# Moving the stick-breaking branch's accumulation into `merged` from the vector engine to the Pool engine, between weight-panel splits

A Trainium2 kernel in raw Bass, reviewed for correctness before it was run.

## The reference

~~~python
import math
import jax, jax.numpy as jnp
from jax import lax
import numpy as np
D_MODEL = 1024
BATCH = 1
SEQ = 1024
DEPTH = 1
HEAD_DIM = 64
NSA_HEADS = 4
NSA_KV_HEADS = 1
NSA_GROUP = NSA_HEADS // NSA_KV_HEADS
CMP_BLOCK = 32
CMP_STRIDE = 16
SEL_BLOCK = 32
SEL_TOPK = 4
WINDOW = 512
FORCE_SCORE = 1.0e4
S5_WIDTH = 256
S5_GROUP = 16
S5_GROUPS = S5_WIDTH // S5_GROUP
S5_STATE = 64
SB_HEADS = 4
D_FF = 2048
CONV_WIDTH = 3
Q_BLOCK = 128
NORM_EPS = 1e-6
NEG_INF = -1e30
N_BRANCHES = 3
NSA_Q = NSA_HEADS * HEAD_DIM
NSA_KV = NSA_KV_HEADS * HEAD_DIM
SB_WIDTH = SB_HEADS * HEAD_DIM
OFF_NSA_Q = 0
OFF_CMP = OFF_NSA_Q + NSA_Q
OFF_SEL = OFF_CMP + 2 * NSA_KV
OFF_WIN = OFF_SEL + 2 * NSA_KV
OFF_NSA_G = OFF_WIN + 2 * NSA_KV
OFF_S5 = OFF_NSA_G + NSA_HEADS * 3
OFF_SB = OFF_S5 + S5_WIDTH
OFF_MG = OFF_SB + 3 * SB_WIDTH
IN_COLS = OFF_MG + N_BRANCHES * D_MODEL
kernel_name = 'hybrid_nsa_s5_stickbreak_convffn'
def rms_norm(x, gain):
    xf = x.astype(jnp.float32)
    y = xf * lax.rsqrt(jnp.mean(xf * xf, axis=-1, keepdims=True) + NORM_EPS)
    return (y * gain.astype(jnp.float32)).astype(x.dtype)
def alibi_slopes(n):
    return jnp.asarray(2.0 ** (-8.0 * np.arange(1, n + 1) / n), dtype=jnp.float32)
def split_heads(a, n):
    return a.reshape(a.shape[0], a.shape[1], n, HEAD_DIM)
def nsa_mixer(q, kc, vc, ks, vs, kw, vw, gate_logits, q_gain, k_gain, cmp_pe, cmp_wk, cmp_wv):
    B, L = q.shape[0], q.shape[1]
    f32 = jnp.float32
    scale = HEAD_DIM ** -0.5
    q = rms_norm(q, q_gain).reshape(B, L, NSA_KV_HEADS, NSA_GROUP, HEAD_DIM)
    slopes = alibi_slopes(NSA_HEADS).reshape(NSA_KV_HEADS, NSA_GROUP)
    n_cmp = (L - CMP_BLOCK) // CMP_STRIDE + 1
    cmp_start = jnp.arange(n_cmp) * CMP_STRIDE
    cmp_idx = cmp_start[:, None] + jnp.arange(CMP_BLOCK)[None, :]
    pe = cmp_pe[:, None, :]
    k_blocks = kc[:, cmp_idx] + pe
    v_blocks = vc[:, cmp_idx] + pe
    k_cmp = rms_norm(jnp.einsum('bnlhd,hlde->bnhe', k_blocks, cmp_wk), k_gain[0])
    v_cmp = jnp.einsum('bnlhd,hlde->bnhe', v_blocks, cmp_wv)
    cmp_end = cmp_start + CMP_BLOCK - 1
    n_sel = L // SEL_BLOCK
    top_k = min(SEL_TOPK, n_sel)
    ks = rms_norm(ks, k_gain[1])
    ks_blk = ks.reshape(B, n_sel, SEL_BLOCK, NSA_KV_HEADS, HEAD_DIM).transpose(0, 3, 1, 2, 4)
    vs_blk = vs.reshape(B, n_sel, SEL_BLOCK, NSA_KV_HEADS, HEAD_DIM).transpose(0, 3, 1, 2, 4)
    sel_start = jnp.arange(n_sel) * SEL_BLOCK
    sel_ids = jnp.arange(n_sel)
    overlap = jnp.clip(jnp.minimum(cmp_start[:, None] + CMP_BLOCK, sel_start[None, :] + SEL_BLOCK)
                       - jnp.maximum(cmp_start[:, None], sel_start[None, :]), 0).astype(f32) / CMP_BLOCK
    kw = rms_norm(kw, k_gain[2])
    kw_pad = jnp.pad(kw, ((0, 0), (WINDOW, 0), (0, 0), (0, 0)))
    vw_pad = jnp.pad(vw, ((0, 0), (WINDOW, 0), (0, 0), (0, 0)))
    gates = jax.nn.sigmoid(gate_logits.astype(f32)).reshape(B, L, NSA_KV_HEADS, NSA_GROUP, 3)
    bi = jnp.arange(B)[:, None, None, None]
    hi = jnp.arange(NSA_KV_HEADS)[None, :, None, None]
    def block(n):
        t0 = n * Q_BLOCK
        qb = lax.dynamic_slice_in_dim(q, t0, Q_BLOCK, axis=1)
        t = t0 + jnp.arange(Q_BLOCK)
        s = jnp.einsum('bqhgd,bnhd->bhgqn', qb, k_cmp).astype(f32) * scale
        dist = t[:, None] - cmp_end[None, :]
        ok = dist >= 0
        s = jnp.where(ok, s - slopes[:, :, None, None] * dist.astype(f32), NEG_INF)
        p_cmp = jax.nn.softmax(s, axis=-1) * ok
        o_cmp = jnp.einsum('bhgqn,bnhd->bqhgd', p_cmp.astype(v_cmp.dtype), v_cmp)
        imp = jnp.einsum('bhgqn,ns->bhqs', p_cmp, overlap)
        cur = t // SEL_BLOCK
        ok_sel = sel_start[None, :] <= t[:, None]
        forced = (sel_ids[None, :] == 0) | (sel_ids[None, :] == cur[:, None])
        score = jnp.where(ok_sel, jnp.where(forced, FORCE_SCORE, imp), -1.0)
        _, idx = lax.top_k(score, top_k)
        k_sel = ks_blk[bi, hi, idx]
        v_sel = vs_blk[bi, hi, idx]
        pos = idx[..., None] * SEL_BLOCK + jnp.arange(SEL_BLOCK)
        dist = t[None, None, :, None, None] - pos
        ok = (dist >= 0)[:, :, None]
        s = jnp.einsum('bqhgd,bhqkld->bhgqkl', qb, k_sel).astype(f32) * scale
        s = jnp.where(ok, s - slopes[None, :, :, None, None, None] * dist[:, :, None].astype(f32), NEG_INF)
        p = jax.nn.softmax(s, axis=(-2, -1))
        o_sel = jnp.einsum('bhgqkl,bhqkld->bqhgd', p.astype(v_sel.dtype), v_sel)
        kb = lax.dynamic_slice_in_dim(kw_pad, t0, WINDOW + Q_BLOCK, axis=1)
        vb = lax.dynamic_slice_in_dim(vw_pad, t0, WINDOW + Q_BLOCK, axis=1)
        kpos = t0 - WINDOW + jnp.arange(WINDOW + Q_BLOCK)
        dist = t[:, None] - kpos[None, :]
        ok = (dist >= 0) & (dist < WINDOW) & (kpos[None, :] >= 0)
        s = jnp.einsum('bqhgd,bkhd->bhgqk', qb, kb).astype(f32) * scale
        s = jnp.where(ok, s - slopes[:, :, None, None] * dist.astype(f32), NEG_INF)
        p = jax.nn.softmax(s, axis=-1)
        o_win = jnp.einsum('bhgqk,bkhd->bqhgd', p.astype(vb.dtype), vb)
        g = lax.dynamic_slice_in_dim(gates, t0, Q_BLOCK, axis=1)
        o = g[..., 0:1] * o_cmp + g[..., 1:2] * o_sel + g[..., 2:3] * o_win
        return o.astype(q.dtype)
    out = lax.map(block, jnp.arange(L // Q_BLOCK))
    return jnp.moveaxis(out, 0, 1).reshape(B, L, NSA_Q)
def s5_mixer(u, a_re, a_im, log_dt, b_re, b_im, c_re, c_im, d_skip, w_glu):
    B, L = u.shape[0], u.shape[1]
    f32 = jnp.float32
    ug = u.astype(f32).reshape(B, L, S5_GROUPS, S5_GROUP)
    dt = jnp.exp(log_dt.astype(f32))[:, None]
    A = lax.complex(a_re.astype(f32), a_im.astype(f32))
    A_bar = jnp.exp(dt * A)
    B_c = lax.complex(b_re.astype(f32), b_im.astype(f32))
    B_bar = ((A_bar - 1.0) / A)[..., None] * B_c
    C_c = lax.complex(c_re.astype(f32), c_im.astype(f32))
    bu = jnp.einsum('blgc,gpc->blgp', ug.astype(B_bar.dtype), B_bar)
    def combine(e1, e2):
        a1, b1 = e1
        a2, b2 = e2
        return a1 * a2, a2 * b1 + b2
    a_seq = jnp.broadcast_to(A_bar, (1, L, S5_GROUPS, S5_STATE))
    _, states = lax.associative_scan(combine, (a_seq, bu), axis=1)
    y = jnp.real(jnp.einsum('blgp,gcp->blgc', states, C_c)) + d_skip.astype(f32) * ug
    y = jax.nn.gelu(y.reshape(B, L, S5_WIDTH)).astype(u.dtype)
    return y * jax.nn.sigmoid(y @ w_glu)
def stick_breaking_mixer(q, k, v):
    B, L = q.shape[0], q.shape[1]
    f32 = jnp.float32
    q = q * jnp.asarray(HEAD_DIM ** -0.5, q.dtype)
    upper = (jnp.arange(Q_BLOCK)[:, None] >= jnp.arange(Q_BLOCK)[None, :]).astype(f32)
    outs = []
    for n in range(L // Q_BLOCK):
        nk = n + 1
        t0 = n * Q_BLOCK
        qb = q[:, t0:t0 + Q_BLOCK]
        kp = k[:, :nk * Q_BLOCK]
        vp = v[:, :nk * Q_BLOCK]
        t = t0 + jnp.arange(Q_BLOCK)
        causal = jnp.arange(nk * Q_BLOCK)[None, :] < t[:, None]
        z = jnp.einsum('bqhd,bshd->bhqs', qb, kp).astype(f32)
        log_keep = jnp.where(causal, jax.nn.log_sigmoid(-z), 0.0)
        r_in = jnp.einsum('bhqmj,js->bhqms',
                          log_keep.reshape(B, SB_HEADS, Q_BLOCK, nk, Q_BLOCK), upper)
        tot = r_in[..., 0]
        later = lax.cumsum(tot, axis=3, reverse=True) - tot
        r = (r_in + later[..., None]).reshape(B, SB_HEADS, Q_BLOCK, nk * Q_BLOCK)
        weight = jnp.where(causal, jnp.exp(jnp.minimum(z + r, 0.0)), 0.0)
        outs.append(jnp.einsum('bhqs,bshd->bqhd', weight.astype(v.dtype), vp))
    return jnp.concatenate(outs, axis=1).reshape(B, L, SB_WIDTH)
def conv_ffn(h, w_up, conv_w, conv_b, w_down):
    u = h @ w_up
    c = u.shape[-1]
    u = lax.conv_general_dilated(u, conv_w[:, None, :].astype(u.dtype), window_strides=(1,),
                                 padding=[(CONV_WIDTH - 1, 0)], dimension_numbers=('NWC', 'WIO', 'NWC'),
                                 feature_group_count=c) + conv_b
    gate, val = jnp.split(u, 2, axis=-1)
    return (jax.nn.gelu(gate) * val) @ w_down
def setup_inputs(seed: int = 0) -> dict:
    key = jax.random.key(seed)
    ks = jax.random.split(key, 32)
    f32 = jnp.float32
    def nrm(k, shape, scale):
        return jax.random.normal(k, shape, f32) * scale
    hd = HEAD_DIM
    return {
        'x': nrm(ks[0], (BATCH, SEQ, D_MODEL), 1.0),
        'norm_mix': 1.0 + nrm(ks[1], (DEPTH, D_MODEL), 0.05),
        'w_in': nrm(ks[2], (DEPTH, D_MODEL, IN_COLS), D_MODEL ** -0.5),
        'nsa_q_gain': 1.0 + nrm(ks[3], (DEPTH, hd), 0.05),
        'nsa_k_gain': 1.0 + nrm(ks[4], (DEPTH, 3, hd), 0.05),
        'cmp_pe': nrm(ks[5], (DEPTH, CMP_BLOCK, hd), 0.1),
        'cmp_wk': nrm(ks[6], (DEPTH, NSA_KV_HEADS, CMP_BLOCK, hd, hd), (CMP_BLOCK * hd) ** -0.5),
        'cmp_wv': nrm(ks[7], (DEPTH, NSA_KV_HEADS, CMP_BLOCK, hd, hd), (CMP_BLOCK * hd) ** -0.5),
        's5_a_re': -0.5 + nrm(ks[8], (DEPTH, S5_GROUPS, S5_STATE), 0.01),
        's5_a_im': math.pi * jnp.arange(S5_STATE, dtype=f32) + nrm(ks[9], (DEPTH, S5_GROUPS, S5_STATE), 0.01),
        's5_log_dt': jax.random.uniform(ks[10], (DEPTH, S5_GROUPS), f32, math.log(1e-3), math.log(1e-1)),
        's5_b_re': nrm(ks[11], (DEPTH, S5_GROUPS, S5_STATE, S5_GROUP), (2 * S5_GROUP) ** -0.5),
        's5_b_im': nrm(ks[12], (DEPTH, S5_GROUPS, S5_STATE, S5_GROUP), (2 * S5_GROUP) ** -0.5),
        's5_c_re': nrm(ks[13], (DEPTH, S5_GROUPS, S5_GROUP, S5_STATE), S5_STATE ** -0.5),
        's5_c_im': nrm(ks[14], (DEPTH, S5_GROUPS, S5_GROUP, S5_STATE), S5_STATE ** -0.5),
        's5_d': nrm(ks[15], (DEPTH, S5_GROUPS, S5_GROUP), 1.0),
        's5_w_glu': nrm(ks[16], (DEPTH, S5_WIDTH, S5_WIDTH), S5_WIDTH ** -0.5),
        'w_br_nsa': nrm(ks[17], (DEPTH, NSA_Q, D_MODEL), NSA_Q ** -0.5),
        'w_br_s5': nrm(ks[18], (DEPTH, S5_WIDTH, D_MODEL), S5_WIDTH ** -0.5),
        'w_br_sb': nrm(ks[19], (DEPTH, SB_WIDTH, D_MODEL), SB_WIDTH ** -0.5),
        'w_out': nrm(ks[20], (DEPTH, D_MODEL, D_MODEL), D_MODEL ** -0.5),
        'norm_ffn': 1.0 + nrm(ks[21], (DEPTH, D_MODEL), 0.05),
        'w_up': nrm(ks[22], (DEPTH, D_MODEL, 2 * D_FF), D_MODEL ** -0.5),
        'conv_w': nrm(ks[23], (DEPTH, CONV_WIDTH, 2 * D_FF), CONV_WIDTH ** -0.5),
        'conv_b': nrm(ks[24], (DEPTH, 2 * D_FF), 0.02),
        'w_down': nrm(ks[25], (DEPTH, D_FF, D_MODEL), D_FF ** -0.5),
    }
def reference(x, norm_mix, w_in, nsa_q_gain, nsa_k_gain, cmp_pe, cmp_wk, cmp_wv,
              s5_a_re, s5_a_im, s5_log_dt, s5_b_re, s5_b_im, s5_c_re, s5_c_im, s5_d, s5_w_glu,
              w_br_nsa, w_br_s5, w_br_sb, w_out, norm_ffn, w_up, conv_w, conv_b, w_down):
    B, L, _ = x.shape
    for i in range(DEPTH):
        h = rms_norm(x, norm_mix[i])
        proj = h @ w_in[i]
        q_a = split_heads(proj[..., OFF_NSA_Q:OFF_NSA_Q + NSA_Q], NSA_HEADS)
        kc = split_heads(proj[..., OFF_CMP:OFF_CMP + NSA_KV], NSA_KV_HEADS)
        vc = split_heads(proj[..., OFF_CMP + NSA_KV:OFF_SEL], NSA_KV_HEADS)
        ks_ = split_heads(proj[..., OFF_SEL:OFF_SEL + NSA_KV], NSA_KV_HEADS)
        vs_ = split_heads(proj[..., OFF_SEL + NSA_KV:OFF_WIN], NSA_KV_HEADS)
        kw = split_heads(proj[..., OFF_WIN:OFF_WIN + NSA_KV], NSA_KV_HEADS)
        vw = split_heads(proj[..., OFF_WIN + NSA_KV:OFF_NSA_G], NSA_KV_HEADS)
        nsa_gates = proj[..., OFF_NSA_G:OFF_S5]
        u_s5 = proj[..., OFF_S5:OFF_SB]
        q_c = split_heads(proj[..., OFF_SB:OFF_SB + SB_WIDTH], SB_HEADS)
        k_c = split_heads(proj[..., OFF_SB + SB_WIDTH:OFF_SB + 2 * SB_WIDTH], SB_HEADS)
        v_c = split_heads(proj[..., OFF_SB + 2 * SB_WIDTH:OFF_MG], SB_HEADS)
        merge_g = jax.nn.sigmoid(proj[..., OFF_MG:].reshape(B, L, N_BRANCHES, D_MODEL))
        o_a = nsa_mixer(q_a, kc, vc, ks_, vs_, kw, vw, nsa_gates, nsa_q_gain[i], nsa_k_gain[i],
                        cmp_pe[i], cmp_wk[i], cmp_wv[i])
        o_b = s5_mixer(u_s5, s5_a_re[i], s5_a_im[i], s5_log_dt[i], s5_b_re[i], s5_b_im[i],
                       s5_c_re[i], s5_c_im[i], s5_d[i], s5_w_glu[i])
        o_c = stick_breaking_mixer(q_c, k_c, v_c)
        merged = (merge_g[:, :, 0] * (o_a @ w_br_nsa[i])
                  + merge_g[:, :, 1] * (o_b @ w_br_s5[i])
                  + merge_g[:, :, 2] * (o_c @ w_br_sb[i]))
        x = x + merged @ w_out[i]
        x = x + conv_ffn(rms_norm(x, norm_ffn[i]), w_up[i], conv_w[i], conv_b[i], w_down[i])
    return x
_drawn_inputs = setup_inputs
def setup_inputs(seed=0):
    import zlib
    import numpy as np
    out = dict(_drawn_inputs(seed))
    spreads = {}
    factors = {'nsa_q_gain': 6.822,
     'nsa_k_gain': 8.0,
     's5_a_re': 64.0,
     's5_a_im': 26.36,
     's5_log_dt': 26.888,
     's5_b_re': 36.832,
     's5_b_im': 37.144,
     's5_c_re': 37.144,
     's5_c_im': 37.256,
     'conv_b': 3.85}
    for name, (base, spread) in spreads.items():
        noise = np.random.default_rng([zlib.crc32(name.encode()), seed]).standard_normal(out[name].shape)
        drawn = base * np.exp(spread * noise) if base else spread * noise
        out[name] = __import__('jax').numpy.asarray(drawn.astype(out[name].dtype))
    for name, factor in factors.items():
        out[name] = (out[name] * factor).astype(out[name].dtype)
    return out
~~~

## The kernel before

This version passed the check below.

Parts that the change does not touch are left out, as marked.

~~~python
from contextlib import ExitStack
import concourse.bass as bass
from concourse import mybir
F32 = mybir.dt.float32
F32R = mybir.dt.float32r
BF16 = mybir.dt.bfloat16
I32 = mybir.dt.int32
ALU = mybir.AluOpType
ACT = mybir.ActivationFunctionType
AX = mybir.AxisListType
P = 128
D = 1024
L = 1024
KC = D // P
TB = L // P
HALF = 512
HD = 64
NH = 4
N_CMP = (L - 32) // 16 + 1
N_SEL = L // 32
TOPK = 4
FF = 2048
S5_CHUNK = 8
EPS = 1e-6
NEG = -1e30
FORCE = 1e4
SLOPES = [2.0 ** (-8.0 * (h + 1) / NH) for h in range(NH)]
SCALE = HD ** -0.5
GELU = ACT.Gelu_apprx_tanh
TWO_PI = 6.283185307179586
PI_A = 6.28125
PI_B = 0.0019350051879882812
PI_C = 3.0199159819567e-07
MAGIC = 12582912.0
OFF_Q, OFF_CMP, OFF_SEL, OFF_G, OFF_S5 = 0, 256, 384, 640, 652
OFF_SB, OFF_MG = 908, 1676
PANELS = [("col", OFF_S5), ("col", OFF_S5 + P)]
# ... lines 38 to 41 left out
P_NSAPROJ = len(PANELS)
# ... lines 43 to 45 left out
P_SBMERGE = len(PANELS)
PANELS += [("merge", (2, j)) for j in range(8)]
P_NSAMERGE = len(PANELS)
PANELS += [("merge", (0, j)) for j in range(8)]
P_OUT = len(PANELS)
HIGH_ON_ACT = [0, *range(2, 9), P_SBMERGE + 1]
PANELS += [("out", (g, i)) for g in range(2) for i in range(4)]
NP = len(PANELS)
SLOT = 1280
SWAP = NP % 2
NKV = 268
KV_ORDER = (4, 5, 6, 7, 0, 1, 2, 3)
def merge_panel(q):
    if q < 8:
        return P_S5MERGE + q if q < 4 else P_NSAPROJ + 5 + q - 4
    return (P_SBMERGE if q < 16 else P_NSAMERGE) + q % 8
def program(nc, x, norm_mix, w_in, nsa_q_gain, nsa_k_gain, cmp_pe, cmp_wk, cmp_wv,
            s5_a_re, s5_a_im, s5_log_dt, s5_b_re, s5_b_im, s5_c_re, s5_c_im, s5_d, s5_w_glu,
            w_br_nsa, w_br_s5, w_br_sb, w_out, norm_ffn, w_up, conv_w, conv_b, w_down, out, x2_dram):
    ctx = ExitStack()
    with ctx:
        def sb(name, shape, dt=F32, at=ctx):
            return at.enter_context(nc.sbuf_tensor(name, shape, dt))
        def sem(name):
            return ctx.enter_context(nc.semaphore(name))
        ps = ctx.enter_context(nc.psum_tensor("ps", [P, 8, HALF], F32))
# ... lines 72 to 101 left out
        plain = ExitStack()
        merged = sb("merged", [P, 8, L], at=plain)
        plain.close()
        merged_r = sb("merged_r", [P, 8, L], F32R, at=mix)
# ... lines 106 to 146 left out
        uT = arena2[:, :].rearrange("p (a n) -> p a n", a=2)
        s5w = merged[:, :, :].rearrange("p a n -> p (a n)")
        u_chunk = s5w[:, 0:2048].rearrange("p (g s c) -> p g s c", g=16, s=8)
        y_chunk = s5w[:, 0:2048].rearrange("p (s g c) -> p s g c", s=8, g=16)
# ... lines 151 to 187 left out
        stick = [a3(1026 + 513 * i, 513) for i in range(2)]
        wgt = [a3(2052 + 512 * i, 512) for i in range(2)] + [merged[:, 6, i * HALF:(i + 1) * HALF] for i in range(2)]
        wT = [a3(3076 + 512 * i, 512) for i in range(2)]
        UNITS = [(h2, q) for h2 in (0, 2) for q in range(2)]
        STEPS = []
# ... lines 193 to 196 left out
        NS = len(STEPS)
        NJ = NS // 2
        UNIT_END = {j: STEPS[2 * j][0] for j in range(NJ) if j == NJ - 1 or STEPS[2 * j + 2][0] != STEPS[2 * j][0]}
        TWO_BANKS = 26
        W_SLOT = [c % 4 for c in range(NS)]
        T_BANK = [2 if c < TWO_BANKS else 2 + c % 2 for c in range(NS)]
        OUT_BANK = [3, 3, 7, 7]
# ... lines 204 to 209 left out
        SB_FIRST = [[(0, 0), (0, 1), (0, 2)], [(0, 3)], [(0, 4)], [(0, 5)], [(0, 6)], [(0, 7)], [(1, 0)], [(0, 8)],
                    [(1, 1), (1, 2)], [(0, 9), (1, 3)]]
        SB_REST = [(1, k) for k in (8, 4, 5, 6, 7, 9)] + [(q, k) for q in (2, 3) for k in (0, 1, 2, 3, 8, 4, 5, 6, 7, 9)]
# ... lines 213 to 234 left out
        NB = NH * N_CMP
# ... lines 236 to 256 left out
        def pT_block(s, i):
            return pT_slot(s, 4)[:, i * P:(i + 1) * P] if s < 2 else pT_slot(s, 4)[:, 2 * i:2 * i + 2, :]
        th_s5, th_nsa = merged[:, 7, :], kvcT
        sems = {}
        def S(name):
# ... lines 262 to 288 left out
        v_dram = nc.dram_tensor("v_down", (4, FF // 2, HALF), F32, kind="Internal").ap()
        merged_dram = nc.dram_tensor("merged_keep", (3, P, L), F32, kind="Internal").ap()
        act_dram = nc.dram_tensor("act_spill", (6, P, L), F32, kind="Internal").ap()
        lag_dram = nc.dram_tensor("lag_keep", (16, 16, S5_CHUNK, 16), F32, kind="Internal").ap()
# ... lines 293 to 295 left out
        ROWS, PIECES = [], []
# ... lines 297 to 303 left out
        NPC = len(PIECES)
        ROW_END = {end: row for row, (n, br, h, end) in enumerate(ROWS)}
        PARTNER = {(ROWS[row][:3], kb): i for i, (row, kb, nb, off) in enumerate(PIECES)}
        PV_OPS = [i for i, (row, *rest) in enumerate(PIECES) if ROWS[row][2] % 2]
        PV_EVEN = {i: PARTNER[ROWS[PIECES[i][0]][:2] + (ROWS[PIECES[i][0]][2] - 1,), PIECES[i][1]] for i in PV_OPS}
        PV_COUNT = {}
        for count, i in enumerate(PV_OPS):
            PV_COUNT[i] = PV_COUNT[PV_EVEN[i]] = count + 1
        N_END = {end: n for n, br, h, end in ROWS if h == NH - 1 and br == "sel"}
        FILLS = 100
        fills = [("fill", k) for k in range(FILLS)]
        ONE_GATE_BANK = (0, 1, 2, 3, 8, 4, 5, 6, 7, 9)
# ... lines 316 to 322 left out
        F = lambda a, b=None: fills[a:a + 1 if b is None else b]
        PLAN = [("cmp", 0)] + F(0) + [("cmp", 1)] + F(1) + [("cmp", 2)] + F(2) + [("cmp", 3)] + F(3)
# ... lines 325 to 333 left out
        TILE_AT = {row[0]: ROWS.index(row) for row in reversed(ROWS)}
        TILE_AT = {m: [i for i, piece in enumerate(PIECES) if piece[0] == row][0] for m, row in TILE_AT.items()}
        PREP = {TILE_AT[m - 1] + d: (kind, m) for m in range(2, TB) for kind, d in (("qa", 1), ("qb", 4))}
        LAG_EXP, LAG_SCALE, LAG_T, LAG_PV, LAG_OUT = 1, 2, 5, 6, 7
# ... lines 338 to 360 left out
        UP_LEFT = ["a11", "a12", "s1", "n2", "s4", "s3", "a22"]
        DN_LEFT = ["a12", "a11", "s1", "n2", "s4", "s3", "a22"]
        DN_RIGHT = [("w", 1, 0), ("w", 0, 0), ("v", 0), ("v", 1), ("w", 1, 1), ("v", 2), ("v", 3)]
        DN_OUT = [(0, 0), (0, 0), (1, 1), (1, 0), (1, 0), (1, 1), (0, 1)]
        DN_GROUP = [0, 1, 0, 1, 0, 1, 1]
        DN_AFTER = {2: 0, 3: 1, 4: 2, 5: 3, 6: 5}
        DN_SUM = {2: 0, 3: 4, 4: 8}
        NPAIR, NPIECE = 28, 56
        PLAIN = 2
        SEVEN = range(PLAIN, 16)
        STREAM = [(j, i) for j in range(PLAIN) for i in range(4)] + [(PLAIN, i) for i in range(5)]
# ... lines 372 to 374 left out
        AT = {piece: n for n, piece in enumerate(STREAM)}
# ... lines 376 to 387 left out
        W_STEPS = []
# ... lines 389 to 393 left out
        W_COUNT = {step: k + 1 for k, step in enumerate(W_STEPS)}
        LOADS = [(0, "w11"), (0, "w21"), (0, "w12"), (0, "w22"), (1, "w11")]
# ... lines 396 to 398 left out
        FREED = []
        UP_RAW = PLAIN * [["w11", "w21", "w12", "w22"]] + 14 * [["w11", "w21", "w11", "w11", "w22", "w12", "w21"]]
# ... lines 401 to 409 left out
        RAW_SLOT = dict(zip(LOADS[:5], (2, 3, 4, 0, 1)))
# ... lines 411 to 425 left out
        UP_ADDS = [(j, i) for j, i in STREAM if j in SEVEN and i in (1, 4, 5)]
        ADD_COUNT = {piece: k + 1 for k, piece in enumerate(UP_ADDS)}
        UP_COPIES = [(j, i) for j, i in STREAM if j in SEVEN and i in (1, 2, 3, 5)]
        COPY_COUNT = {piece: k + 1 for k, piece in enumerate(UP_COPIES)}
        def up_bank(j, name):
            return 4 * (j % 2) + {"c11": 0, "c21": 1, "c12": 2, "c22": 3}[name]
        V_AFTER = {P_NSAMERGE + k: e for e, k in enumerate((1, 2, 3, 4, 5, 6, 10, 11))}
# ... lines 433 to 457 left out
        def _(eng):
            def load_x(tiles):
                for t in tiles:
                    eng.dma_start(merged[:, t, :], x[0, t * P:(t + 1) * P, :]).then_inc(S(f"landed{t}"), 16)
            load_gain = eng.dma_start(gain1[:, :], norm_mix[0].rearrange("(c p) -> p c", p=P),
                                      allow_slow_non_contiguous=True)
# ... lines 464 to 502 left out
            for p, (kind, arg) in enumerate(PANELS):
# ... lines 504 to 558 left out
                if p == merge_panel(9) + 3:
                    eng.wait_ge(S("merge_done"), 4)
                    for j in range(2):
                        eng.dma_start(merged_dram[j], merged[:, j, :]).then_inc(S("merged_moved"), 16)
                if p == merge_panel(10) + 3:
                    eng.wait_ge(S("merge_done"), 6)
                    eng.dma_start(merged_dram[2], merged[:, 2, :]).then_inc(S("third_moved"), 16)
                if p == P_NSAMERGE + 1:
                    eng.wait_ge(S("sc_fill"), NPC)
                    for j in range(3):
                        eng.dma_start(merged[:, j, :], merged_dram[j]
                                      ).then_inc(S("merged_moved") if j < 2 else S("third_moved"), 16)
                if p == P_NSAMERGE + 2:
# ... lines 572 to 578 left out
                if p == P_OUT + 3:
                    eng.wait_ge(S("mT_lo"), KC)
                    for hf in range(2):
                        eng.dma_start(merged[:, 4 * hf:4 * hf + 4, :],
                                      x[0, hf * HALF:(hf + 1) * HALF, :].rearrange("(t p) d -> p t d", p=P)
                                      ).then_inc(S("x_again"), 16)
# ... lines 585 to 614 left out
            for hf in range(2):
                eng.dma_start(x2_dram[hf * HALF:(hf + 1) * HALF, :].rearrange("(t p) d -> p t d", p=P),
                              merged[:, 4 * hf:4 * hf + 4, :]).then_inc(S("x2_saved"), 16)
            for piece in LOADS[5:]:
                load_block(piece)
# ... lines 620 to 646 left out
        def _(eng):
# ... lines 648 to 658 left out
            eng.tensor_copy(ident16[:, :], ident[:, :]).then_inc(S("ident_ready"), 1)
            then(eng.memset(row_even, 1.0))
            select(row_even, [[-32, 4]], ALU.is_ge, 0.0, 0, 1)
            eng.affine_select(out=row_even, in_=row_even, pattern=[[32, 4]], compare_op=ALU.is_ge, fill=0.0,
                              base=15, channel_multiplier=-1).then_inc(S("row_even"), 1)
            def split(p, n, s_in, v_in, s_hi, s_lo):
                if s_in:
                    eng.wait_ge(s_in, v_in)
                    eng.tensor_tensor(wh[:, p, 0:n], raw[:, p, 0:n], zero1[:, 0:1].broadcast_to((P, n)),
                                      ALU.add).then_inc(s_hi[0], 1)
                eng.wait_ge(*s_hi)
                eng.tensor_tensor(wl[:, p, 0:n], raw[:, p, 0:n], wh[:, p, 0:n].bitcast(F32),
                                  ALU.subtract).then_inc(s_lo, 1)
            def split_panel(p):
                if p in HIGH_ON_ACT:
                    split(p % 2, n_elem(PANELS[p][0]), None, 0, (S("w_hi"), p + 1), S("w_split"))
                    return
                if p >= 2:
                    eng.wait_ge(S("prod"), prod_after[p - 2] + (p == 2))
                split(p % 2, n_elem(PANELS[p][0]), S(f"w_in{p % 2}"), landed[p], (S("w_hi"), p + 1), S("w_split"))
            split_panel(0)
            split_panel(1)
            then(eng.memset(strict_mask[:, :], 0.0))
            select(strict_mask[:, :], [[-1, P]], ALU.is_gt, NEG, 0, 1)
            then(eng.memset(diag_mask[:, :], 0.0))
            select(diag_mask[:, :], [[-1, P]], ALU.is_ge, NEG, 0, 1)
            then(eng.memset(cmp_mask[:, :, :], 0.0))
            select(cmp_mask[:, :, :], [[P, TB], [-16, N_CMP]], ALU.is_ge, NEG, -31, 1)
            then(eng.memset(cmp_ok[:, :], 1.0))
            select(cmp_ok[:, :], [[-16, N_CMP]], ALU.is_ge, 0.0, -31, 1)
            then(eng.memset(sel_m[:, :, :], 1.0))
            select(sel_m[:, :, :], [[P, TB], [-32, N_SEL]], ALU.is_ge, 0.0, -32, 1)
            then(eng.memset(sel_m[:, :, 0:1], 0.0))
            then(eng.memset(sel_a[:, :, :], 0.0))
            select(sel_a[:, :, :], [[P, TB], [-32, N_SEL]], ALU.is_ge, FORCE, -32, 1)
            select(sel_a[:, :, :], [[P, TB], [-32, N_SEL]], ALU.is_ge, -1.0, 0, 1)
            eng.memset(sel_a[:, :, 0:1], FORCE).then_inc(S("consts"), 1)
            split_panel(2)
            eng.wait_ge(S("norm_xn"), TB)
            eng.memset(s5w[:, 4096:6144], 0.0).then_inc(S("toep_zero"), 1)
            for p in range(3, P_NSAPROJ + 9):
                split_panel(p)
            eng.wait_ge(S("normed"), 1)
            eng.wait_ge(S("w_split"), P_NSAPROJ + 9)
            then(eng.memset(edge_mask[:, :], 0.0))
            select(edge_mask[:, :], [[1, P]], ALU.is_gt, NEG, 0, -1)
            then(eng.memset(kselT[64:P, :], 0.0))
            then(eng.memset(kwinT[64:96, :], 0.0))
            then(eng.iota(kselT[64:65, :], pattern=[[1, L]], base=0, channel_multiplier=0,
                          allow_small_or_imprecise_dtypes=True))
            then(eng.iota(kwinT[64:65, :], pattern=[[1, L]], base=0, channel_multiplier=0,
                          allow_small_or_imprecise_dtypes=True))
            then(eng.memset(kselT[96:P, :], 1.0))
            select(kselT[96:P, :], [[1, L]], ALU.is_ge, 0.0, 0, -32)
            select(kselT[96:P, :], [[-1, L]], ALU.is_ge, 0.0, 31, 32)
            then(eng.memset(php, 0.0))
            for i in range(4):
                then(eng.memset(score[:, :, 32 + i:33 + i], -2.0 - i))
                then(eng.memset(tomark[:, :, 4 + i:5 + i], -2.0 - i))
            eng.wait_ge(S("kT_ps"), 4)
            then(eng.iota(kcmpT[64:65, 0:N_CMP], pattern=[[16, N_CMP]], base=31, channel_multiplier=0,
                          allow_small_or_imprecise_dtypes=True))
            eng.wait_ge(S("cmp_done"), 2)
            then(eng.memset(qT[64:P, :, :, :], 0.0))
            for h in range(NH):
                then(eng.memset(qT[64:65, :, h, :], SLOPES[h]))
            eng.memset(zero1[:, :], 0.0).then_inc(S("nsa_consts"), 1)
            eng.wait_ge(S("nsa_consts"), 1)
            def sum_v(e):
                w11, w12, w22, w21 = vsum[e % 2]
                eng.wait_ge(S(f"landed{5 + e % 2}"), 16 + 64 * (e // 2 + 1))
                for i, (to, a, b) in enumerate(((w11, w11, w12), (w12, w12, w22), (w22, w11, w22), (w21, w22, w21))):
                    if i:
                        eng.wait_ge(S("v_sum"), 4 * e + i)
                    eng.tensor_tensor(to, a, b, ALU.add).then_inc(S("v_sum"), 1)
            for p in range(P_NSAPROJ + 9, NP):
                split_panel(p)
                if p in V_AFTER:
                    sum_v(V_AFTER[p])
            def weight_sum(j, v):
                w11, w12, w21, w22 = [raw_block((j, name)) for name in ("w11", "w12", "w21", "w22")]
                if v == 1:
                    landed_block(eng, (j, "w12"))
                elif v == 2:
                    landed_block(eng, (j, "w22"))
                    eng.wait_ge(S("fw_split"), W_COUNT["low", AT[j, 2]])
                elif v == 4:
                    eng.wait_ge(S("fw_split"), W_COUNT["sum", j, 2])
                to, a, b = {1: (w11, w11, w12), 2: (w11, w11, w22), 3: (w12, w12, w22), 4: (w21, w11, w21)}[v]
                eng.tensor_tensor(to, a, b, ALU.add).then_inc(S("fw_split"), 1)
            def weight_low(n):
                eng.wait_ge(S("fw_hi"), n + 1)
                eng.tensor_tensor(wlf[:, w_slot(n)], raw_piece(n), whf[:, w_slot(n)].bitcast(F32), ALU.subtract
                                  ).then_inc(S("fw_split"), 1)
            def weight_piece(n):
                j, i = STREAM[n]
                if j in SEVEN and i == 3:
                    weight_sum(j, 2)
                weight_low(n)
                if j in SEVEN and i == 1:
                    weight_sum(j, 1)
                if j in SEVEN and i == 4:
                    weight_sum(j, 3)
                    weight_sum(j, 4)
            for n in range(3):
                weight_piece(n)
            for c in range(KC):
                eng.wait_ge(S("n2lo"), c + 1)
                eng.tensor_tensor(hx32[:, c if c < 4 else c + 4, :], hTh[:, c, T0].bitcast(F32),
                                  hTl[:, c, T0].bitcast(F32), ALU.add).then_inc(S("h_pool"), 1)
                if c == 3:
                    weight_piece(3)
            for n in range(4, AT[2, 0]):
                weight_piece(n)
            for c in range(4):
                eng.wait_ge(S("n2hi"), 25 + c)
                eng.wait_ge(S("n2lo"), 33 + c)
                eng.tensor_tensor(hxl[:, c, :], hx32[:, c, :], hxh[:, c, :].bitcast(F32), ALU.subtract
                                  ).then_inc(S("h_pool"), 1)
            for n in range(AT[2, 0], len(STREAM)):
                weight_piece(n)
        @block.tensor
        def _(eng):
            mm = eng.matmul
            def mm3(out_, ah, al, bh, bl, first, last):
                mm(out_, ah, bh, start=first, stop=False, skip_group_check=True)
                mm(out_, ah, bl, start=False, stop=False, skip_group_check=True)
                return mm(out_, al, bh, start=False, stop=last, skip_group_check=True)
            def norm_transposes(tag, hf, groups=range(KC)):
                eng.wait_ge(S("ident_ready"), 1)
                for c in groups:
                    g = hf * KC + c
                    if tag == "n2" and 8 <= g < 12:
                        eng.wait_ge(S("x2_part"), TB + g - 3)
                    elif tag == "n2" and g >= 4:
                        eng.wait_ge(S("n2lo"), 2 * g - 14 if g >= 8 else g - 3)
                    elif g >= 8:
                        eng.wait_ge(S(tag + "lo"), g - 3)
                    elif tag == "n2":
                        eng.wait_ge(S("x2_part"), TB + g + 1)
                    for k in range(4):
                        t = 4 * hf + k
                        eng.wait_ge(S("norm_xn"), first[tag] + t + 1)
                        ins = eng.transpose(ps[:, n_bank(g, tag), k * P:(k + 1) * P],
                                            xn[t % 6][:, c * P:(c + 1) * P], ident[:, :])
                    ins.then_inc(S(tag + "ps"), 1)
            def panel_ready(p):
                eng.wait_ge(S("w_split"), p + 1)
            def col_half(p, hf, bank, part=None, low=None):
                s = p % 2
                for kc in range(KC) if part is None else (2 * part, 2 * part + 1):
                    w = slice(kc * P, (kc + 1) * P)
                    t = slice(hf * HALF, (hf + 1) * HALF)
# ... lines 812 to 851 left out
            def branch_half(q, hf):
# ... lines 853 to 856 left out
                if q < 4:
                    eng.wait_ge(S("glu_sig"), 4)
                    if q or hf:
                        eng.wait_ge(S("br_read"), 2 * q + hf)
                elif q == 4:
                    eng.wait_ge(S("br_read"), 8)
                elif q == 16:
                    eng.wait_ge(S("br_read"), 32)
                    eng.wait_ge(S("on_read"), TB)
                else:
                    eng.wait_ge(S("br_read"), 2 * (q - 1) + hf + 1)
                for k in range(2):
                    w = slice(1024 + k * P, 1024 + (k + 1) * P)
# ... lines 870 to 1093 left out
            for i in range(2):
                panel_ready(p + 3 + i)
                s = (p + 3 + i) % 2
                for tb in KV_ORDER:
                    if i == 0 and tb >= 4:
                        eng.wait_ge(S("th_done"), 8)
                        eng.wait_ge(S("br_read"), 8)
                        eng.wait_ge(S("o_read"), 4)
                    elif i == 0:
# ... lines 1103 to 1117 left out
            eng.wait_ge(S("kq_normed"), 1)
            eng.wait_ge(S("br_read"), 12)
            for b in range(4):
                for k in range(4):
# ... lines 1122 to 1124 left out
            def fill(k):
# ... lines 1126 to 1145 left out
                else:
                    eng.wait_ge(S("br_read"), 2 * q + (hf if q >= 8 else hf - 1))
                for k in range(2):
                    w = slice(1024 + k * P, 1024 + (k + 1) * P)
# ... lines 1150 to 1162 left out
            for op in PLAN:
# ... lines 1164 to 1208 left out
                elif kind == "pvc":
# ... lines 1210 to 1212 left out
                    else:
                        eng.wait_ge(S("br_read"), 16)
                    for h in range(NH):
                        r = slice(HD * (h % 2), HD * (h % 2) + HD)
# ... lines 1217 to 1289 left out
            def out_tiles(g, i, tiles):
                p = P_OUT + 4 * g + i
                panel_ready(p)
                for tb in tiles:
                    if i == 0:
# ... lines 1295 to 1298 left out
                        elif tb < 4:
                            eng.wait_ge(S("br_read"), 45 + tb)
                        else:
                            eng.wait_ge(S("p_exp"), NPC)
# ... lines 1303 to 1388 left out
        def _(eng):
# ... lines 1390 to 1394 left out
            def norm_tiles(tag, source_ready, t0, t1):
                for tb in range(t0, t1 + 1):
                    if tb < t1:
                        source_ready(tb)
                        if tb >= 6:
                            eng.wait_ge(S(tag + "ps"), 8)
                        eng.activation(xn[tb % 6], merged[:, tb, :], ACT.Square,
                                       accum_out=rowss[:, 0, tb:tb + 1]).then_inc(S("norm_ss"), 1)
                    if tb > t0:
# ... lines 1404 to 1479 left out
            def merge_gate(q, hf):
                p = merge_panel(q)
                th = th_s5 if q < 7 else th_nsa
                eng.wait_ge(S("prod"), prod_before(p) + gate_prod(q, hf))
                if 1 <= q <= 8:
                    eng.wait_ge(S("br_read"), 2 * (q - 1) + hf + 1)
                elif q > 8:
                    eng.wait_ge(S("merge_done"), 2 * (q - 9) + hf + 1)
                eng.activation(th[:, hf * HALF:(hf + 1) * HALF], ps[:, hf + 4 if q < 6 else 0 if 8 <= q < 16 else hf, :], ACT.Tanh, scale=0.5
                               ).then_inc(S("th_done"), 1)
# ... lines 1490 to 1534 left out
            for op in PLAN:
# ... lines 1536 to 1543 left out
                elif kind == "split":
                    eng.wait_ge(S("prod"), prod_after[merge_panel(7)])
                    eng.wait_ge(S("o_read"), 4)
                    for k in range(2):
                        eng.activation(br_h[:, k, :], mixT[:, k, :], ACT.Copy).then_inc(S("mix_hi"), 1)
                    eng.wait_ge(S("w_split"), P_SBMERGE + 1)
                    panel_high(P_SBMERGE + 1)
                elif kind == "half_exp":
                    eng.wait_ge(S("pc_sub"), n + 1)
# ... lines 1553 to 1616 left out
            def mixed_high(j):
                eng.wait_ge(S("merge_done"), 16 + 2 * j + 2)
                dst = first_h[:, j, :] if j < 3 else hTh[:, j, :]
                eng.activation(dst, merged[:, j, :], ACT.Copy, scale=0.5).then_inc(S("mT_hi"), 1)
            for q in range(16, 24):
                for hf in range(2):
# ... lines 1623 to 1754 left out
        def _(eng):
# ... lines 1756 to 1763 left out
            def norm_tiles(tag, t0, t1, before=lambda tb: None):
                for tb in range(t0, t1 + 1):
# ... lines 1766 to 1770 left out
                    if tb > t0:
                        t = tb - 1
                        eng.wait_ge(S("norm_rt"), first[tag] + t + 1)
                        then(eng.reciprocal(rowss[:, 2, t:t + 1], rowss[:, 1, t:t + 1]))
                        ts(xn[t % 6], merged[:, t, :], rowss[:, 2, t:t + 1], None, ALU.mult
                           ).then_inc(S("norm_xn"), 1)
            def norm_low(tag, gain, hf, groups=range(KC)):
# ... lines 1778 to 1917 left out
            eng.memset(tab[0][:, :, 0:1], 1.0)
            then(eng.memset(tab[1][:, :, 0:1], 0.0))
            for k in range(7):
                n = 2 ** k
                times([x[:, :, n:2 * n] for x in tab], [x[:, :, 0:n] for x in tab],
                      by8([er(3 + k, 0), er(3 + k, 1)], n), t3(n))
            powers(c_pow, p_nat, c_own, (ALU.add, ALU.subtract)).then_inc(S("c_pow"), 1)
            eng.wait_ge(S("c_pow"), 1)
            def chunk_states(hf):
                C, Sn = [x[:, 4 * hf:4 * hf + 4, :].rearrange("p i j -> p (i j)") for x in tab]
                v_re, v_im = ps[:, 4 + 2 * hf, :], ps[:, 5 + 2 * hf, :]
                eng.wait_ge(S("v_ps"), 2)
                tt(tm[0], v_re, C, ALU.mult)
                tt(tm[1], v_im, Sn, ALU.mult)
                tt(tm[2], v_im, C, ALU.mult)
                tt(tm[3], v_re, Sn, ALU.mult).then_inc(S("v_read"), 1)
                eng.wait_ge(S("v_read"), hf + 1)
                tt(tm[0], tm[0], tm[1], ALU.add)
                then(tt(tm[2], tm[2], tm[3], ALU.subtract))
                for k in range(4):
                    for ri in range(2):
                        ins = eng.tensor_tensor_scan(tm[1 + 2 * ri][:, k * P:(k + 1) * P],
                                                     over(mag8[:, 4 * hf + k:4 * hf + k + 1], (P, P)),
                                                     tm[2 * ri][:, k * P:(k + 1) * P], 0.0, ALU.mult, ALU.add)
                then(ins)
                tt(tm[0], tm[1], C, ALU.mult)
                then(tt(tm[2], tm[3], Sn, ALU.mult))
                tt(tm[1], tm[1], Sn, ALU.mult)
                then(tt(tm[3], tm[3], C, ALU.mult))
                v = [x.rearrange("p (i j) -> p i j", i=4)[:, :, 0:P - 1] for x in tm]
                x_re, x_im = [x[:, 4 * hf:4 * hf + 4, :] for x in x_st]
                for x in (x_re, x_im):
                    eng.memset(x[:, :, 0:1], 0.0)
                tt(x_re[:, :, 1:P], v[0], v[2], ALU.subtract)
                tt(x_im[:, :, 1:P], v[1], v[3], ALU.add).then_inc(S("x_ready"), 1)
                eng.wait_ge(S("x_ready"), hf + 1)
            chunk_states(0)
            chunk_states(1)
            def y_evac():
                yp = y_chunk.rearrange("p s (h k r) c -> p h r k s c", h=2, r=2)
                for b in range(4):
                    eng.wait_ge(S("s5_y_ps"), b + 1)
                    eng.tensor_copy(yp[:, b // 2, b % 2], ps[:, 4 + b, :].rearrange("p (k s c) -> p k s c", k=4, s=8)
                                    ).then_inc(S("yc_read"), 1)
            def y_skip():
                for b in range(4):
                    m, s0 = b // 2, b % 2 * 4
                    eng.wait_ge(S("yT_ps"), b + 1)
                    t = [x[:, m, :].rearrange("p (j s) -> p j s", s=S5_CHUNK)[:, :, s0:s0 + 4] for x in (uT, mixT)]
                    stt(t[1], t[0], sm(3)[:, m:m + 1], ps[:, 4 + b, :].rearrange("p (s j) -> p j s", s=4),
                        ALU.mult, ALU.add).then_inc(S("y_read"), 1)
            def s5_glu(oc):
                for hf in range(2):
                    k = 2 * oc + hf
                    t = slice(hf * HALF, (hf + 1) * HALF)
                    eng.wait_ge(S("glu_sig"), k + 1)
                    then(tt(gl[k], gl[k], mixT[:, oc, t], ALU.mult))
                    then(eng.tensor_copy(br_h[:, oc, t], gl[k]))
                    ins = tt(br_l[:, oc, t], gl[k], br_h[:, oc, t].bitcast(F32), ALU.subtract)
                    if hf:
                        ins.then_inc(S("br_ready"), 1)
                if oc:
                    then(eng.tensor_copy(mixT[:, 0, 0:HALF], qS[:, 0, 0:HALF]))
            def merge(q, halves=(0, 1)):
                p = merge_panel(q)
                th = th_s5 if q < 7 else th_nsa
                for hf in halves:
                    t = slice(hf * HALF, (hf + 1) * HALF)
                    bank = 6 if q < 4 else 2 if 8 <= q < 16 else 6 + hf if q < 6 else 2 + hf
                    eng.wait_ge(S("th_done"), 2 * q + hf + 1)
                    eng.wait_ge(S("prod"), prod_before(p) + branch_prod(q, hf))
                    if q in (16, 18):
                        eng.wait_ge(*((S("merged_moved"), 64) if q == 16 else (S("third_moved"), 32)))
                    dst = merged[:, q % 8, t] if q < 8 else th[:, t]
                    stt(dst, th[:, t], 1.0, ps[:, bank, :], ALU.add, ALU.mult).then_inc(S("br_read"), 1)
                    if q >= 8:
                        eng.wait_ge(S("br_read"), 2 * q + hf + 1)
                        tt(merged[:, q % 8, t], merged[:, q % 8, t], th[:, t], ALU.add
                           ).then_inc(S("merge_done"), 1)
            eng.wait_ge(S("consts"), 1)
            carries = [0]
            def sb_scan(c):
                g, h, n, kb, nb, first = STEPS[c]
                c0, e = c_left(c), c % 2
                a, z = stick[e], over(zero1[:, 0:1], (P, HALF + 1 - c0))
                eng.wait_ge(S("keep_done"), c + 1)
                if c >= 2:
                    eng.wait_ge(S("w_ready"), c - 1)
                carry = 1.0 if kb or n < 4 else rowss[:, 0, e:e + 1]
                if n >= 4 and not kb:
                    eng.wait_ge(S("carry"), carries[0])
                eng.tensor_tensor_scan(a[:, c0:HALF + 1][:, ::-1], keep[e][:, c0:HALF + 1][:, ::-1], z, carry,
                                       ALU.mult, ALU.add).then_inc(S("stick_done"), 1)
            def sb_weight(c):
                c0, e = c_left(c), c % 2
                eng.wait_ge(S("stick_done"), c + 1)
                if STEPS[c][3]:
                    carries[0] += 1
                    eng.tensor_copy(rowss[:, 0, e:e + 1], stick[e][:, c0:c0 + 1]).then_inc(S("carry"), 1)
                eng.wait_ge(S("sig_done"), c + 1)
                w = wgt[W_SLOT[c]][:, c0:HALF]
                tt(w, w, stick[e][:, c0 + 1:HALF + 1], ALU.mult).then_inc(S("w_ready"), 1)
            def sb_o(g):
                h2, q = UNITS[g]
                dst = qS if g < 1 else mixT
                eng.tensor_copy(dst[:, h2 // 2, q * HALF:(q + 1) * HALF], ps[:, OUT_BANK[g], :]).then_inc(S("o_read"), 1)
            for i in range(2):
                ins = eng.memset(keep[i][:, HALF:HALF + 1], 1.0)
            then(ins)
            for j in range(NJ + 3):
                if j < NJ:
                    for e in range(2):
                        sb_scan(2 * j + e)
                    for e in range(2):
                        sb_weight(2 * j + e)
                if j - 2 in UNIT_END:
                    eng.wait_ge(S("pv_done"), j - 1)
                    sb_o(UNIT_END[j - 2])
                if j == 2:
                    y_evac()
                if j == S5_Y + 1:
                    y_skip()
                if j in (S5_GLU + 2, S5_GLU + 4):
                    s5_glu((j - S5_GLU) // 2 - 1)
                for q, k in sb_fills(j - 1):
                    if k >= 8:
                        merge(q, (k - 8,))
            for m in range(16, 22):
                p = P_NSAPROJ
                evac(m, prod_before(p) + m - 15 if m < 18 else prod_before(p + 2) + m - 17)
                if m == 17:
                    eng.wait_ge(S("const_in"), 16 * 9)
                    then(ts(minus_gain2[:, :], gain2[:, :], -1.0, None, ALU.mult))
                    then(ts(convw[:, :, 18:32], convw[:, :, 18:32], -1.0, None, ALU.mult))
                    eng.wait_ge(S("main_free"), 18)
                    for b in range(2):
                        ins = tt(cmp_in[:, 16 * b:16 * b + 16, :],
                                 kvcT.rearrange("p (n l) -> p l n", l=16)[:, :, b:b + N_CMP],
                                 over(peT[:, 16 * b:16 * b + 16].unsqueeze(2), (P, 16, N_CMP)), ALU.add)
                    ins.then_inc(S("cmp_in"), 1)
            for i, tb in enumerate(KV_ORDER):
                eng.wait_ge(S("prod"), prod_before(P_NSAPROJ + 4) + i + 1)
                eng.tensor_copy(kv_tok[:, tb, :], ps[:, tb, 0:256])
                if i % 4 == 3:
                    t0 = KV_ORDER[i - 3]
                    eng.tensor_copy(gates[:, t0:t0 + 4, :], ps[:, t0:t0 + 4, 256:NKV]).then_inc(S("kv_read"), 1)
            qv = q_tok.rearrange("p t (h d) -> p (t h) d", h=NH)
            kvv = kv_tok.rearrange("p t (b d) -> p t b d", b=4)[:, :, 0:4:2, :]
            sqq = sq_tmp.rearrange("p (a d) -> p a d", d=HD)
            sqk = sq_tmp[:, 0:1024].rearrange("p (t b d) -> p t b d", t=TB, b=2)
            eng.wait_ge(S("kv_read"), 2)
# ... lines 2069 to 2220 left out
            eng.wait_ge(S("on_read"), TB)
            eng.wait_ge(S("prod"), prod_after[P_SBMERGE + 7])
            for k in range(2):
                then(eng.tensor_copy(br_h[:, k, :], mixT[:, k, :]))
                tt(br_l[:, k, :], mixT[:, k, :], br_h[:, k, :].bitcast(F32), ALU.subtract).then_inc(S("br_ready"), 1)
            def mixed_low(j):
                eng.wait_ge(S("mT_hi"), j + 1)
                high, low = (first_h[:, j, :], first_l[:, j, :]) if j < 3 else (hTh[:, j, :], hTl[:, j, :])
                stt(low, merged[:, j, :], 0.5, high.bitcast(F32), ALU.mult, ALU.subtract).then_inc(S("mT_lo"), 1)
            for q in range(16, 24):
                merge(q)
# ... lines 2232 to 2236 left out
            def x2_part(g, tb):
                p = P_OUT + 4 * g + 3
                eng.wait_ge(S("prod"), prod_before(p - 1 if g and tb < 4 else p) + (tb - 4 if g and tb >= 4 else tb) + 1)
                a = merged[:, tb, g * HALF:(g + 1) * HALF]
                tt(a, a, ps[:, tb, :], ALU.add).then_inc(S("x2_part"), 1)
            for tb in range(TB):
# ... lines 2243 to 2380 left out
_INS = ['x', 'norm_mix', 'w_in', 'nsa_q_gain', 'nsa_k_gain', 'cmp_pe', 'cmp_wk', 'cmp_wv',
        's5_a_re', 's5_a_im', 's5_log_dt', 's5_b_re', 's5_b_im', 's5_c_re', 's5_c_im', 's5_d', 's5_w_glu',
        'w_br_nsa', 'w_br_s5', 'w_br_sb', 'w_out', 'norm_ffn', 'w_up', 'conv_w', 'conv_b', 'w_down']
def kernel(**inputs):
# ... lines 2385 to 2390 left out
    for name in _INS:
        a = _np.ascontiguousarray(inputs[name])
        arrays[f"in_{name}"] = a
        args.append(nc.dram_tensor(f"in_{name}", a.shape, _mybir.dt.from_np(a.dtype), kind="ExternalInput").ap())
    out = nc.dram_tensor("out_x", (1, L, D), F32, kind="ExternalOutput").ap()
    x2 = nc.dram_tensor("x2_keep", (L, D), F32, kind="Internal").ap()
# ... lines 2397 to 2400 left out
~~~

## The change

The vector engine is busy with attention work while the merge of the second branch runs in the fills. For q = 8 to 15 it now only forms `(th + 1) * ps`, and the SBUF-only addition into `merged` is done by the Pool engine in a new `add_branch`, one half before and one half after each panel split. Pool signals `merge_done` for these sixteen halves, so the gates and DMAs that wait on that semaphore keep their thresholds. The vector engine keeps both steps for q = 16 to 23.

~~~diff
--- before.py
+++ after.py
@@ -730,10 +730,20 @@
                 for i, (to, a, b) in enumerate(((w11, w11, w12), (w12, w12, w22), (w22, w11, w22), (w21, w22, w21))):
                     if i:
                         eng.wait_ge(S("v_sum"), 4 * e + i)
                     eng.tensor_tensor(to, a, b, ALU.add).then_inc(S("v_sum"), 1)
+            def add_branch(q, hf):
+                eng.wait_ge(S("br_read"), 2 * q + hf + 1)
+                t = slice(hf * HALF, (hf + 1) * HALF)
+                eng.tensor_tensor(merged[:, q % 8, t], merged[:, q % 8, t], th_nsa[:, t], ALU.add
+                                  ).then_inc(S("merge_done"), 1)
             for p in range(P_NSAPROJ + 9, NP):
+                q = p - P_SBMERGE + 6
+                if 8 <= q < 16:
+                    add_branch(q, 0)
                 split_panel(p)
+                if 8 <= q < 16:
+                    add_branch(q, 1)
                 if p in V_AFTER:
                     sum_v(V_AFTER[p])
             def weight_sum(j, v):
                 w11, w12, w21, w22 = [raw_block((j, name)) for name in ("w11", "w12", "w21", "w22")]
@@ -1989,9 +1999,9 @@
                     if q in (16, 18):
                         eng.wait_ge(*((S("merged_moved"), 64) if q == 16 else (S("third_moved"), 32)))
                     dst = merged[:, q % 8, t] if q < 8 else th[:, t]
                     stt(dst, th[:, t], 1.0, ps[:, bank, :], ALU.add, ALU.mult).then_inc(S("br_read"), 1)
-                    if q >= 8:
+                    if q >= 16:
                         eng.wait_ge(S("br_read"), 2 * q + hf + 1)
                         tt(merged[:, q % 8, t], merged[:, q % 8, t], th[:, t], ALU.add
                            ).then_inc(S("merge_done"), 1)
             eng.wait_ge(S("consts"), 1)
~~~

## The check

The check is the build for the chip, then a run in the instruction-level simulator with its race detector on. The run must end, and the outputs must be finite and agree with the reference within bounds. The ways it can end:

A. it passes
B. a data race: two accesses to the same memory (SBUF, PSUM or DRAM) that nothing orders, a PSUM bank conflict among them
C. a semaphore race: a wait that different increments can meet, or an increment or clear that is not ordered with a wait and can change what the wait sees
D. deadlock or hang: instructions wait on each other for ever, whether the build finds the cycle, the simulator stops, or the run times out
E. NaN or inf turns up in an output or on the way
F. wrong values: finite, but they differ from the reference by more than the check allows
G. a read of memory that was never written or still holds another tile's data, or an access out of bounds
H. the build refuses the kernel: no space, an operand or instruction that the hardware rules do not allow, or a check of the builder such as low-precision accumulation
I. the chip stops the program with an error

## The review, before the run

**Trip counts.** `q = p - P_SBMERGE + 6` gives q = 8 at panel `P_SBMERGE + 2` and q = 15 at `P_NSAMERGE + 1`. The Pool loop starts at `P_NSAPROJ + 9`, which is `P_SBMERGE`, so all eight values occur. Pool makes 16 increments of `merge_done` and the vector engine makes 16 more for q = 16 to 23. The total of 32 is unchanged.

**Inputs of the addition.** `add_branch` waits `br_read >= 2*q + hf + 1`, which only the vector engine increments, in order. This covers the `stt` that wrote `th_nsa[:, t]` and the earlier write of `merged[:, q % 8, t]` for q < 8. Safe.

**Reuse of `th_nsa` for q = 9 to 15.** The scalar engine overwrites a half after `merge_done >= 2*(q-9) + hf + 1`. Within this range only Pool increments, in the order (8,0), (8,1), (9,0), and so on, so each count names one addition. Safe.

**DMA of rows 0 to 2.** The waits on 4 and 6 are met by Pool's (9,1) and (10,1). Safe.

**Deadlock.**
- `add_branch(8, 0)` precedes the split of `P_SBMERGE + 2`, which the tensor engine first needs for q = 10. The tensor engine must see `br_read` 17 before the second branch half of q = 8, so that addition adds no cycle.
- `add_branch(q, 1)` waits for products of panel p - 2, which was split two trips before.
- The sync wait on 4 at `P_SBMERGE + 4` needs the split of `P_SBMERGE + 3`, whose load belongs to the sync iteration before it.
- No cycle found.

**Rules and numerics.** The operands are SBUF fp32, and Pool touches no PSUM. It is the same addition of the same values.

**Handover at q = 15 to 16.** This place deserves the least trust. `merge_done` now has two producers. Pool's sixteenth increment is (15,1), and the vector engine's first is (16,0). Formerly both came from one engine in program order.

What the vector engine's (16,0) increment waits for:
- `th_done` 33, from the scalar gate (16,0). That gate needs `merge_done >= 2*7 + 0 + 1 = 15`, which is Pool's (15,0).
- The branch product of panel `P_NSAMERGE`, whose split lies before Pool's (14,1).
- `br_read` 32 and `on_read`, which do not involve Pool's (15,1).
- `merged_moved` 64, which is a DMA behind `sc_fill`.

None of these waits for Pool's (15,1). That addition sits after `split_panel(P_NSAMERGE + 1)`, which is two Pool passes over a panel of up to 1280 columns and may also wait for the panel's load.

With the semaphore at 15, the scalar gate (16,1) waits for `2*7 + 1 + 1 = 16`. Either Pool's (15,1) or the vector engine's (16,0) can supply that count. If the vector engine does, the tanh overwrites the second half of `th_nsa` while Pool has still to read it for row 7.

The Trainium skill's big-picture page says engines run independently and meet only through semaphores, so the old program order no longer helps. The split of `P_NSAMERGE + 2` does follow (15,1), but the tensor engine first needs it for q = 18. The visible `w_split` waits therefore come too late.

Timing is close. After the products of panel `P_SBMERGE + 7`, Pool does the split and then a 512-column addition. The vector engine does four 1024-column operations, then waits for a short branch product. Even if Pool usually wins, nothing visible orders the two increments. A vector-engine wait on `merge_done >= 16` before its first addition, or a separate semaphore for Pool, would close it.

An omitted line could still order the two, most plausibly on the tensor engine's path into the q = 16 branch. The shown lines of that path do not.

If the increments do swap, the `th_nsa` overwrite is also a data race. If they do not swap, the ambiguous count at the wait on 16 is the fault.

Chances: A 17%, B 9%, C 64%, D 4%, E 1%, F 3%, G 1%, H 1%, I 0%.

Forecast: C

## The result

The version failed with a semaphore race.

~~~text
SemaphoreRace: DVE (I-13549) increments semaphore 122:merge_done from 16 to 17 and is not ordered after Activation (I-10653)'s wait for it >= 16, which can be met by Pool (I-858) (incremented it to 16) and also by this update: on hardware the wait may pass after either.
~~~

## The repair

A later version passed the same check. Against the failing version:

~~~diff
--- before.py
+++ after.py
@@ -1996,18 +1996,19 @@
                     bank = 6 if q < 4 else 2 if 8 <= q < 16 else 6 + hf if q < 6 else 2 + hf
                     eng.wait_ge(S("th_done"), 2 * q + hf + 1)
                     eng.wait_ge(S("prod"), prod_before(p) + branch_prod(q, hf))
                     if q in (16, 18):
                         eng.wait_ge(*((S("merged_moved"), 64) if q == 16 else (S("third_moved"), 32)))
                     dst = merged[:, q % 8, t] if q < 8 else th[:, t]
                     stt(dst, th[:, t], 1.0, ps[:, bank, :], ALU.add, ALU.mult).then_inc(S("br_read"), 1)
                     if q >= 16:
                         eng.wait_ge(S("br_read"), 2 * q + hf + 1)
+                        eng.wait_ge(S("merge_done"), 16)
                         tt(merged[:, q % 8, t], merged[:, q % 8, t], th[:, t], ALU.add
                            ).then_inc(S("merge_done"), 1)
             eng.wait_ge(S("consts"), 1)
             carries = [0]
             def sb_scan(c):
                 g, h, n, kb, nb, first = STEPS[c]
                 c0, e = c_left(c), c % 2
                 a, z = stick[e], over(zero1[:, 0:1], (P, HALF + 1 - c0))
                 eng.wait_ge(S("keep_done"), c + 1)
~~~

## Why

**The fault.** The change gives `merge_done` two producers. `add_branch` on Pool increments it for q = 8 to 15, which is 16 increments. `merge` on the vector engine keeps its own under `if q >= 16:`, another 16. Nothing shown orders Pool's last increment before the vector engine's first, yet a scalar-engine wait reads the count as if that order held.

That wait is in `merge_gate`: `eng.wait_ge(S("merge_done"), 2 * (q - 9) + hf + 1)`. For q = 16, hf = 1 it asks for 2*7 + 1 + 1 = 16. It is meant to say that addition (15,1) has finished reading the second half of `th_nsa`, since the tanh that follows overwrites that half.

**Which increments can supply 16.** Pool's sixteenth is (15,1). In code order it stands after `split_panel(p)` for p = `P_NSAMERGE + 1`. The vector engine's first is (16,0). Its visible requirements are:
- `th_done` 33, from gate (16,0), which itself needs `merge_done` 2*7 + 0 + 1 = 15, so Pool's (15,0) is done;
- the branch product of q = 16, for which the tensor engine waits `br_read` 32 and `on_read`;
- `merged_moved` 64, and then its own `br_read` 33.

None of these needs Pool's (15,1). With the count at 15, either increment can make it 16.

**The message.** In the simulated run Pool came first, to 16, and the vector engine then went from 16 to 17. The detector reports the other possible order. The vector-engine update it names must be (16,0). Addition (16,1) needs `th_done` 34, which the scalar engine signals only after passing its wait for 16, so (16,1) is ordered after that wait.

Gate (16,0)'s wait for 15 is not exposed in the same way. The vector engine's first increment needs `th_done` 33, which comes after that wait.

Before the change both additions ran on the vector engine, so program order made the sixteenth increment always (15,1).

**The repair.** The one added line is `eng.wait_ge(S("merge_done"), 16)`, before the vector engine's addition. At (16,0) the vector engine has made no increment yet, so 16 can come only from Pool's sixteen. Every vector-engine increment therefore follows Pool's (15,1). Any value of 16 or more now proves that addition is finished.

The vector engine's update to 17 is still not ordered after the scalar wait. That is harmless, because by then the condition the wait stands for already holds.

This cures the fault and does not merely silence the check: it creates the missing order between the two producers. The later version passed, so the wait adds no deadlock. Pool's (15,1) needs `br_read` 32, which the vector engine signals earlier in its own program. The line runs for all sixteen halves of q = 16 to 23. Only the first needs it, and the other fifteen are redundant. No other line of the repair is involved.

**Not settled.** The run does not show how close the two increments were, or whether the vector engine could come first in practice. A separate semaphore for Pool's additions would be another cure (not run).

## On a chip

It could do harm: if the vector engine's (16,0) addition finished before Pool's (15,1), the scalar engine could overwrite half of `th_nsa` while Pool still had to read it, and row 7 of `merged` would be wrong without an error. This rests on the code and on the Trainium skill's big-picture page, which says the engines run in parallel and synchronise only through semaphores; no chip run is shown, and in the simulated run Pool came first.

## The review in hindsight

The forecast was right, and so was the cause. The deciding step was to list what the vector engine's (16,0) increment waits for, and to find that "None of these waits for Pool's (15,1)". The review then worked the gate's threshold out as `2*7 + 1 + 1 = 16` and named both increments that could supply it. These match the Pool update, the vector-engine update and the scalar wait in the tool's message.

The remedy it offered first, "A vector-engine wait on `merge_done >= 16` before its first addition", is the line the repair adds. It also chose correctly between the semaphore race and the data race that would follow from a swap. Its reservation about an omitted line ordering the two was fair, and the run showed that no such order exists. No real flaw affects the result.

## What to carry to other kernels

When part of a stream of increments moves to another engine, unchanged totals and thresholds are not enough: the program order between the old increments is lost at each handover. At the handover, take each wait on that semaphore, below the last moved count as well as at or past it, and list every increment that could supply it. If the second producer's first increment does not depend on the first producer's last, make it wait for that count. In the later version above, one added line with such a wait was enough to pass the check.
